# A change to a kernel

A Trainium2 kernel in raw Bass. Each change is traced through the code before it is run; then its result is given, and at the end why.

## The inputs

From the reference program:

~~~python
D_MODEL = 1024
BATCH = 1
SEQ = 512
DEPTH = 1
CHUNK = 64
MIX_WIDTH = D_MODEL
ATTN_WIDTH = MIX_WIDTH // 2
N_HEADS = 8
HEAD_DIM = ATTN_WIDTH // N_HEADS
POOL_WIDTH = MIX_WIDTH - ATTN_WIDTH
POOL_WINDOWS = (2, 4, 8, 16)
N_POOL_GROUPS = len(POOL_WINDOWS)
POOL_GROUP = POOL_WIDTH // N_POOL_GROUPS
IN_WIDTH = 3 * ATTN_WIDTH + N_HEADS + POOL_WIDTH
D_FF = -(-(8 * D_MODEL) // (3 * 256)) * 256
Q_BLOCK = 128
EPS = 1e-6
DEPTH_2 = 2
ROPE_THETA = 500000.0
NORM_EPS = 1e-6
N_MIXERS = 2
DA_HEADS = 8
DA_HEAD_DIM = D_MODEL // (2 * DA_HEADS)
DA_ROT = DA_HEAD_DIM // 4
MLA_HEADS = 16
MLA_Q_RANK = 384
MLA_KV_RANK = 256
MLA_NOPE = 64
MLA_ROPE = 32
MLA_V = 64
FFN_HIDDEN = 2816
CONV_WIDTH = 3
N_DA_LAYERS = (DEPTH_2 + N_MIXERS - 1) // N_MIXERS
N_MLA_LAYERS = DEPTH_2 // N_MIXERS
_drawn_inputs = setup_inputs
def setup_inputs(seed=0):
    out = dict(first_inputs(seed))
    for name, value in second_inputs(seed + 1).items():
        if name != "x":
            out[name + "_2"] = value
    return out
def setup_inputs(seed=0):
    import zlib
    import numpy as np
    out = dict(_drawn_inputs(seed))
    spreads = {}
    factors = {'attn_norm_g_2': 4.182,
     'ffn_norm_g_2': 6.633,
     'da_lam_q1_2': 8.0,
     'da_subln_g_2': 7.915,
     'mla_q_norm_g_2': 21.463,
     'mla_kv_norm_g_2': 23.728,
     'ffn_conv_b_2': 6.418,
     'final_norm_g_2': 32.286}
    for name, (base, spread) in spreads.items():
        noise = np.random.default_rng([zlib.crc32(name.encode()), seed]).standard_normal(out[name].shape)
        drawn = base * np.exp(spread * noise) if base else spread * noise
        out[name] = __import__('jax').numpy.asarray(drawn.astype(out[name].dtype))
    for name, factor in factors.items():
        out[name] = (out[name] * factor).astype(out[name].dtype)
    return out
~~~

## The kernel

This version passes the check below. Parts that the changes do not touch are left out, as marked.

~~~python
from contextlib import ExitStack
import concourse.bass as bass
from concourse import mybir
P = 128
S = 512
D = 1024
SLOT = 1024
FW = 528
EPS = 1e-6
PARTS = (range(0, 4), range(4, 8), range(8, 11))
BIG = float(2.0 ** 100)
F32 = mybir.dt.float32
# ... lines 13 to 16 left out
C_ID, C_MA, C_MC, C_ONE = 0, 128, 256, 384
# ... lines 18 to 23 left out
V_N1, V_N2, V_FG, V_AN, V_FN, V_PS, V_QN, V_KN, V_SL, V_CV = 0, 8, 16, 24, 40, 56, 60, 63, 65, 66
V_END = 66 + 352
LN_EXP = "natural_log_exp_and_others"
NT, NFS, NB, NRAW, NSP = 34, 9, 8, 2, 3
STN = 8
WAIT = "wait"
SIGNALS = {
# ... lines 31 to 37 stand in the diff
    "diag": {"dve": 1}, "over": {"pe": 1}, "over_copy": {"act": 1},
    "tok_qk": {"act": 1}, "tok_q": {"act": 1}, "tok_k": {"act": 1}, "tok_lat": {"act": 1}, "tok_f": {"act": 1},
    "rope": {"pool": 3}, "heads": {"pe": 1},
    "key_row": {"act": 1}, "score": {"pe": 1}, "max": {"dve": 1}, "exp": {"act": 1},
    "p_one": {"dve": 2}, "p_two": {"dve": 4}, "turn": {"pe": 1}, "value": {"pe": 1},
    "o_sq": {"act": 1}, "o_copy": {"act": 1}, "o_scale": {"dve": 1},
    "gate_in": {"dve": 2}, "gate_exp": {"act": 2}, "gate_log": {"dve": 1}, "gate_sum": {"pe": 1},
    "gate_base": {"dve": 1}, "gate_rows": {}, "gate_cq": {"act": 1},
    "scaled": {"dve": 1}, "silu": {"act": 1}, "tap2": {"act": 1}, "tap1": {"dve": 1}, "tap0": {"dve": 1},
    "prod": {"dve": 1}, "u_zero": {"pool": 1}, "window": {"pool": 1}, "ramp": {"pool": 1}, "less": {"dve": 1},
    "fg_cols": {"dve": 1}, "settle": {"dve": 1}, "lam_in": {"dve": 1}, "lam_exp": {"act": 1}, "lam": {"dve": 3},
# ... lines 49 to 53 left out
        self.kind = kind
        for name, value in fields.items():
            object.__setattr__(self, name, value)
class Group:
    done = turned = False
# ... lines 59 to 62 left out
        self.i, self.free, self.ready = i, [], []
class Ring:
    def __init__(self, n):
        self.fr = [Slot(i) for i in range(n)]
    def get(self):
        s = self.fr.pop(0)
        s.ready = []
        return s
    def put(self, s, *done):
        s.free = list(done)
        self.fr.append(s)
class Engine:
    def __init__(self, e):
        self.e, self.past = e, {}
    def wait_ge(self, sem, count):
        if self.past.get(id(sem), 0) < count:
            self.past[id(sem)] = count
            self.e.wait_ge(sem, count)
def counts(items):
    out = []
    for x in items:
        if isinstance(x, list):
            out += counts(x)
        elif x is not None:
            out.append(x)
    return out
LAG = {"pe": 100.0, "act": 40.0, "dve": 40.0, "pool": 120.0}
HIDDEN = {"pe": 0.0, "act": 85.0, "dve": 80.0, "pool": 0.0}
PATIENCE = {"pe": 100.0, "act": 60.0, "dve": 60.0, "pool": 0.0}
def width_of(ap):
    n = 1
    for x in ap.shape[1:]:
        n *= x
    return n
def takes(kind, eng, f):
    def mm(n):
        return max(110.0, n / 2.19)
    def act(n, cols=0):
        return 170.0 + 93.0 * cols + 0.83 * n
    def dve(n):
        return 150.0 + 1.04 * n
# ... lines 104 to 109 stand in the diff
            return 3 * mm(512)
        if kind == "score":
            return (3 if f["gate"] is None else 4) * mm((f["i"] + 1) * P) + 62
        if kind == "value":
            return 3 * sum(mm(n * P) for n in range(1, 5))
        if kind == "turn":
            return 110.0 * (f["i"] + 1)
        if kind == "sums":
            return 450.0 * len(f["xs"])
        return {"gate_sum": 2500.0, "vec": 150.0}.get(kind, 440.0)
    if eng == "act":
        if kind in ("hi", "square"):
            return act(width_of(f["src"]), 0 if isinstance(f["scale"], float) else 1)
        if kind == "exp":
# ... lines 124 to 143 stand in the diff
        return 5000.0 if width_of(f["v1"]) == 256 else 2100.0
    return {"acc": 1595.0, "window": 1250.0, "kpe_copy": 1130.0, "k_zero": 520.0, "ramp": 220.0}.get(kind, 120.0)
def build(nc, a, out):
    with ExitStack() as ctx:
        def sb(name, shape, dt):
            return ctx.enter_context(nc.sbuf_tensor(name, shape, dt))
        def sem(name):
            return ctx.enter_context(nc.semaphore(name))
        XT = sb("XT", [P, 8, S], F32)
        RAW = sb("RAW", [P, NRAW, SLOT], F32)
        WH = sb("WH", [P, NSP, SLOT], F32R)
        WL = sb("WL", [P, NSP, SLOT], F32R)
        CN = sb("CN", [P, C_END], F32)
        RC = sb("RC", [P, 384], F32R)
        VEC = sb("VEC", [P, V_END], F32)
        TOK = sb("TOK", [P, 4, 672], F32)
        FS = sb("FS", [P, NFS, FW], F32)
        R = sb("R", [P, NT, S], F32R)
        KT = sb("KT", [P, 16, S], F32R)
        PT = sb("PT", [P, 2, 20 * P], F32R)
        SM = sb("SM", [P, 640], F32)
        BK = [ctx.enter_context(nc.psum_tensor(f"bk{i}", [P, S], F32)) for i in range(NB)]
        on = {f"{kind}_{eng}": sem(f"{kind}_{eng}") for kind, engs in SIGNALS.items() for eng in engs}
        s_raw = [sem(f"s_raw{i}") for i in range(NRAW)]
        s_x = [sem(f"s_x{i}") for i in range(4)]
        s_id, s_n1, s_cv, s_cn, s_st, s_tri, s_lm, s_c, s_fin = (sem(n) for n in (
            "s_id", "s_n1", "s_cv", "s_cn", "s_st", "s_tri", "s_lm", "s_c", "s_fin"))
        s_out = [sem(f"s_out{i}") for i in range(8)]
        IDN, ONES = CN[:, C_ID:C_ID + P], CN[:, C_ONE:C_ONE + P]
        IDR, MASK_C, MASK_H = RC[:, 0:P], RC[:, P:2 * P], RC[:, 2 * P:3 * P]
        def col(c):
            return VEC[:, c:c + 1]
        steps, made, newest = [], {}, {}
# ... lines 177 to 184 left out
        strands, ready_at, free_at = [], {}, dict.fromkeys(LAG, 0.0)
# ... lines 186 to 204 left out
        def step(kind, **fields):
            return kind, fields
# ... lines 207 to 214 left out
        serial, hot = [0], []
        def spawn(gen, rank=1):
            serial[0] += 1
            strands.append(Strand(gen, (rank, serial[0])))
            return strands[-1]
# ... lines 220 to 248 left out
        tiles, fsl, banks = Ring(NT), Ring(NFS), Ring(NB)
        taken = {"gemm": 0, "one": 0}
        cap = {"gemm": NB, "one": 4, "kept": 0}
        def bank(use="one"):
            while not banks.fr or taken[use] >= cap[use]:
                yield None
            taken[use] += 1
            b = banks.get()
            b.use = use
            return b
        def put_bank(b, *done):
            taken[b.use] -= 1
            banks.put(b, *done)
# ... lines 262 to 271 left out
        def fill(pair, n=0):
            while len(tiles.fr) < 2 + n:
                yield None
            pair.h, pair.l = tiles.get(), tiles.get()
            return pair
        queue = []
        def ticket():
            t = Group()
            queue.append(t)
            return t
        def fill_by(t, pairs):
            while queue[0] is not t:
                yield None
            for p in pairs:
                yield from fill(p, cap["kept"])
            queue.pop(0)
# ... lines 288 to 300 stand in the diff
        def chunk(nk, width, *pieces):
            chunks.append((nk, width, pieces))
        def wap(w, r0, nk, c0, cw):
            return w[r0:r0 + nk * P, c0:c0 + cw].rearrange("(t p) c -> p t c", p=P)
        w_in, w_out = a["w_in"][0], a["w_out"][0]
        w_gate, w_up, w_down = a["w_gate"][0], a["w_up"][0], a["w_down"][0]
# ... lines 307 to 315 stand in the diff
                    chunk(n, 264, (0, wap(w, k * P, n, vo + g * 256, 256)), (256, wap(w, k * P, n, extra, 8)))
            else:
                for k in (0, 4):
                    chunk(4, 256, (0, wap(w, k * P, 4, vo + g * 256, 256)))
        def plan_rows(w, r0, nk):
            for c in (0, 512):
                for k in range(0, nk, 2):
                    chunk(2, 512, (0, wap(w, r0 + k * P, 2, c, 512)))
        def plan_last_rows(w, r0):
            for k in (0, 1):
                chunk(1, 1024, (0, wap(w, r0 + k * P, 1, 0, 1024)))
        def plan_ffn(part, pieces, down):
            for fb in PARTS[part]:
                for k in range(0, 8, 2):
# ... lines 330 to 336 stand in the diff
        plan_rows(w_out, 0, 2)
        chunk(4, 128, (0, a["w_pool"][0].rearrange("g c d -> c g d")))
        plan_rows(w_out, 512, 4)
        plan_last_rows(w_out, 256)
        for part in range(len(PARTS)):
            plan_ffn(part, ((w_gate, 0), (w_up, 0)), w_down)
        for g in range(4):
            plan_qk(qkv, g, 0, 1024)
# ... lines 345 to 352 left out
        for k in range(0, 8, 2):
            chunk(2, 512, (0, wap(m_in, k * P, 2, 0, 512)))
        for k in (0, 4):
            chunk(4, 160, (0, wap(m_in, k * P, 4, 512, 160)))
        for g in range(4):
            chunk(2, 384, (0, wap(uq, 0, 2, g * 384, 384)))
            chunk(1, 384, (0, wap(uq, 256, 1, g * 384, 384)))
            if g == 2:
                plan_rows(m_o, 0, 2)
            chunk(2, 512, (0, wap(ukv, 0, 2, g * 512, 512)))
# ... lines 363 to 367 left out
        landed, lands, w_split, w_low, w_used = [], {}, {}, {}, {}
        raw_cnt = [0] * NRAW
        for n, (nk, width, pieces) in enumerate(chunks):
            raw_cnt[n % NRAW] += 16 * len(pieces)
            landed.append(raw_cnt[n % NRAW])
        at, wires = [0], [0.0]
        def coming(n, t):
            nk, width, _ = chunks[n]
            wires[0] = max(wires[0], t) + nk * width * P * 4 / 190.0
            ready_at[id(s_raw[n % NRAW]), landed[n]] = wires[0] + 2500.0
        def high_weights(which):
            for n in which:
# ... lines 380 to 392 stand in the diff
                    coming(n + NRAW, at_time(lo.dve))
        def weights():
            n = at[0]
            at[0] += 1
            while n not in w_low:
                yield None
            return n, chunks[n][0], w_low[n].dve
        def newest_use():
            return w_used[at[0] - 1]
        def gemm_f(X, nk_total, nm, evict, m0=0):
            bk, k = [None] * nm, 0
            while k < nk_total:
                n, nk, split = yield from weights()
                xs = [X[k + j] for j in range(nk)]
                while any(x.ready is None for x in xs):
                    yield None
                for m in range(nm):
                    if bk[m] is None:
                        bk[m] = yield from bank("gemm")
                    st = yield step("gemm_f", n=n, m=m, bank=bk[m].i, xs=[(x.h.i, x.l.i) for x in xs], start=k == 0,
                                    stop=k + nk == nk_total, after=counts([split, *[x.ready for x in xs], *(bk[m].free if k == 0 else [])]))
# ... lines 414 to 418 left out
        def gemm_t(X, nk_total, width, evict):
            bk, k = [None] * 4, 0
            while k < nk_total:
                n, nk, split = yield from weights()
# ... lines 423 to 425 left out
                for t in range(4):
                    if bk[t] is None:
                        bk[t] = yield from bank("gemm")
                    st = yield step("gemm_t", n=n, t=t, bank=bk[t].i, width=width, xs=[(x.h.i, x.l.i) for x in xs], start=k == 0,
                                    stop=k + nk == nk_total, after=counts([split, *[x.ready for x in xs], *(bk[t].free if k == 0 else [])]))
                    if t == 3:
                        w_used[n] = st.pe
                    if k + nk == nk_total:
                        spawn(evict(t, bk[t], st.pe))
                k += nk
        def root(x, n, inv_d, after):
            v, l, y, c, o = (small(n) for _ in range(5))
            st = yield step("root_in", x=x, v=v, inv_d=inv_d, after=counts(after))
# ... lines 439 to 441 left out
        class Norm:
            rooted = spread = b = None
            shut, uses, squared = False, 0, None
            def __init__(self, g=0, split=True, cols=None, sq_cols=None, bc=True, inv_d=1.0 / D, scaled=False):
                self.inv_d, self.bcast, self.scaled = inv_d, bc, scaled
                self.cols, self.sq_cols, self.g, self.split = cols, sq_cols, g, split
                self.sums = [None, None]
# ... lines 449 to 456 stand in the diff
                    spawn(self.square(f, 1), 2)
# ... lines 458 to 464 stand in the diff
                sq = yield step("square", dst=FS[:, s.i, 0:S], src=XT[:, f, :], scale=sc, after=counts([x_done[f], s.free]))
                self.squared = sq.act
                if self.sums[which] is None:
                    self.sums[which] = (s, sq.act)
                else:
# ... lines 470 to 473 left out
                    st = yield step("acc", acc=FS[:, acc.i, 0:S], x=FS[:, s.i, 0:S], after=counts([before, sq.act]))
                    self.sums[which] = (acc, st.pool)
                    fsl.put(s, st.pool)
                self.whole[which] += 1
            def total(self):
                r = self
                n = 2 if r.sq_cols is not None else 1
# ... lines 481 to 484 left out
                st = yield step("sums", bank=bk.i, xs=[FS[:, s.i, 0:S] for s, _ in accs],
# ... lines 486 to 528 left out
        x_done = [[] for _ in range(8)]
# ... lines 530 to 542 left out
        def last_residual(O, nxt):
            ws, add = [], add_x(nxt)
            for ms in (range(6), range(6, 8)):
                bk = {}
                for k in (0, 1):
                    if len(ws) == k:
                        ws.append((yield from weights()))
                    n, _, split = ws[k]
                    while O[k].ready is None:
                        yield None
                    for m in ms:
                        if k == 0:
                            bk[m] = yield from bank("gemm")
                        st = yield step("gemm_f", n=n, m=m, bank=bk[m].i, xs=[(O[k].h.i, O[k].l.i)], start=k == 0, stop=k == 1,
                                        after=counts([split, O[k].ready, *(bk[m].free if k == 0 else [])]))
                        if k == 1:
                            spawn(add(m, bk[m], st.pe))
                    if m == 7:
                        w_used[n] = st.pe
            for pair in O:
                drop(pair, newest_use())
        def landing(s, t):
            ready_at[id(s), 16] = t
            return (s, 16)
# ... lines 567 to 606 stand in the diff
            put_bank(b, st.act)
            flags.vec = True
        def constants():
            while any(x.ready is None for x in N.X):
                yield None
            yield from vectors(V_N2, 66)
            fsl.put(stg[0], newest["act"])
            yield step("consts", after=[(s_cn, 16)])
            flags.consts = True
            b = yield from bank()
            st = yield step("cvec", bank=b.i, src=FS[0:88, stg[1].i, 0:4 * P], after=counts(b.free))
# ... lines 618 to 630 stand in the diff
        def turn_heads(c0, width, n, after, ups, put):
            b = yield from bank()
            st = yield step("heads", bank=b.i, c0=c0 + n * width, width=width, after=counts([b.free, after]))
            ups.append(st.pe)
            done = yield from put(n, BK[b.i], st.pe)
            put_bank(b, *done)
        def q_tiles(rows, Q):
            def put(n, bank, done):
                lo = yield from split_pair(Q[n], bank[0:rows, :], [done], rows=slice(0, rows))
                return [lo]
            return put
        def k_tiles(base):
            def put(n, bank, done):
                parts, his = [(base + (2 * n + x) * 2, slice(64 * x, 64 * x + 64)) for x in (0, 1)], []
                for i, r in parts:
# ... lines 646 to 652 stand in the diff
        def k_tiles64(base):
            def put(n, bank, done):
                i = base + 2 * n
                while i not in lat.k:
                    yield None
                lo = yield from halves(KT[0:64, i, :], KT[0:64, i + 1, :], bank[0:64, :], [done], None, kfree[i] + kfree[i + 1])
                kready[i] = [lo, lat.k[i]]
                return [lo]
            return put
        def attention(groups, kind, lag):
# ... lines 663 to 667 left out
            state.scored = state.turned = state.headed = 0
            state.halves = {}
            def key_rows(G, h, u):
                while u > state.scored + 2 or not (flags.consts and G.gated) or not tiles.fr:
                    yield None
                ck = tiles.get()
                st = yield step("key_row", dst=R[:, ck.i, :], src=G.ck, head=G.h0 + h, after=counts([ck.free, G.ck_done]))
# ... lines 675 to 741 left out
            def values(n):
# ... lines 743 to 747 left out
                pair = G.O[h if kind == "da" else h // 2]
# ... lines 749 to 762 left out
                O = BK[b.i]
# ... lines 764 to 782 left out
                else:
                    rows = slice(64 * odd, 64 * odd + 64)
# ... lines 785 to 825 left out
        def qkv_group(G, g, N, kind, spent, prior=None, before=None, between=None):
# ... lines 827 to 889 left out
        def gates():
# ... lines 891 to 908 left out
            cut = yield from split_pair(c, BK[b.i][0:8, :], [st.pe], rows=slice(0, 8))
# ... lines 910 to 966 left out
        def mix():
            n, nk, split = yield from weights()
# ... lines 969 to 1040 left out
        def settle(N):
# ... lines 1042 to 1047 left out
        def lam_sums():
            s = yield from fslot()
            emit("lam_load", i=s.i, after=counts(s.free))
            ready_at[id(s_lm), 64] = free_at["dve"] + 4000.0
            ls, subg = small(4), small(1)
            st = yield step("lam_in", i=s.i, ls=ls, after=[(s_lm, 64)])
            fsl.put(s, st.dve)
            st = yield step("lam_exp", ls=ls, after=[st.dve])
            st = yield step("lam", ls=ls, subg=subg, after=[st.act])
            for G in Gs:
                G.nlam, G.subg = ls[:, 3:4], subg
# ... lines 1059 to 1119 left out
        def mla_group(G, g, prior, before):
# ... lines 1121 to 1164 left out
            spawn(turn_in())
            for n in range(4):
                spawn(turn_k(n))
                spawn(turn_q(n))
# ... lines 1169 to 1173 left out
            if g == 3:
                for pair in CX:
                    drop(pair, newest_use())
        fgg = small(8)
        def products():
            cap["gemm"], cap["kept"] = 5, 3
            spawn(gates(), 0)
            yield from qkv_group(A0, 0, N, "fg", False)
            attention([A0, A1], "fg", 2)
            yield from qkv_group(A1, 1, N, "fg", False, A0)
# ... lines 1184 to 1189 stand in the diff
            yield from residual(MX, 4)
            N2 = Norm(g=V_N2)
            spawn(gates_over())
            cap["gemm"] = 6
            yield from last_residual(A1.O, N2)
            st = yield step("fg_cols", dst=fgg, after=[])
            cap["gemm"], cap["kept"] = NB, 0
            last = Group()
            def da_norm():
                last.n = Norm(cols=fgg, sq_cols=VEC[:, V_FG:V_FG + 8])
                return last.n
# ... lines 1201 to 1207 stand in the diff
                prior, before = (Gs[g - 1] if g else A1), (Gs[g - 2] if g > 1 else None)
                yield from qkv_group(Gs[g], g, ND, "da", g == 3, prior, before, first_part() if g == 2 else None)
            for g in (1, 2):
                yield from till(Gs[g])
                yield from residual(Gs[g].O, 2)
            N3 = Norm(g=V_FN)
            cap["gemm"] = 6
            yield from last_residual(Gs[3].O, N3)
            cap["gemm"] = NB
# ... lines 1217 to 1221 left out
            cap["gemm"] = 5
            for f in range(5):
                spawn(turn_lat(f), 0)
            spawn(latents(), 0)
            spawn(kpe(), 0)
            yield from gemm_t(NM.X, 8, 512, ev_lat(NM, 0, 512))
            yield from gemm_t(NM.X, 8, 160, ev_lat(NM, 512, 160))
# ... lines 1229 to 1255 left out
        def one_out(NL, t, c, g):
            b = yield from bank()
            st = yield step("out_turn", t=t, c=c, bank=b.i, after=counts([b.free, *x_done[4 * c:4 * c + 4]]))
            o = yield from fslot()
            st = yield step("out_scale", dst=FS[:, o.i, 0:S], bank=b.i, r=NL.r[:, t:t + 1], g=FS[:, g.i, 0:S],
                            after=counts([st.pe, o.free, NL.rooted]))
            put_bank(b, st.dve)
            emit("out_store", t=t, c=c, src=FS[:, o.i, 0:S], after=[st.dve])
            fsl.put(o, (s_out[2 * t + c], 16))
        spawn(products(), 3)
        run()
        assert at[0] == len(chunks)
        def sync_program(e):
            w = Engine(e)
            def load(n):
                nk, width, pieces = chunks[n]
                dst = RAW[:, n % NRAW, 0:nk * width].rearrange("p (t c) -> p t c", c=width)
                for o, src in pieces:
                    e.dma_start(dst[:, :, o:o + src.shape[2]], src).then_inc(s_raw[n % NRAW], 16)
            x = a["x"][0]
            xq = x.rearrange("(t p) c -> p t c", p=P)
# ... lines 1277 to 1284 stand in the diff
            for name in ("norm1_g", "norm2_g", "final_g", "attn_norm_g_2", "ffn_norm_g_2", "pool_scale", "mla_q_norm_g_2",
                         "mla_kv_norm_g_2", "da_subln_g_2"):
                v = a[name].rearrange("(t p) -> t p", p=P) if name == "final_g" else a[name].rearrange("l (t p) -> (l t) p", p=P)
                if r0:
                    e.dma_start(FS[r0:r0 + v.shape[0], stg[0].i, 0:P], v).then_inc(s_st, 16)
                r0 += v.shape[0]
# ... lines 1291 to 1297 left out
            for st in steps:
                if st.kind == "load":
                    w.wait_ge(*st.of.dve)
                    load(st.n)
# ... lines 1302 to 1307 left out
                elif st.kind == "gate_rows":
                    for done in st.after:
                        w.wait_ge(*done)
                    for r0, src, dst in st.rows:
                        e.dma_start(FS[r0:29 + r0:4, dst, 0:S], R[0:8, src, :].bitcast(F32)).then_inc(s_c, 16)
# ... lines 1313 to 1317 left out
                elif st.kind == "fin_load":
                    for done in st.after:
                        w.wait_ge(*done)
                    for c in (0, 1):
                        src = a["final_norm_g_2"][512 * c:512 * c + 512].partition_broadcast(P)
                        e.dma_start(FS[:, st.at[c], 0:S], src).then_inc(s_fin, 16)
# ... lines 1324 to 1330 left out
        def tensor_program(e):
# ... lines 1332 to 1339 left out
            for st in steps:
                k = st.kind
                if k == "gemm_f":
                    for done in st.after:
                        w.wait_ge(*done)
                    nk, width, _ = chunks[st.n]
                    m, top = st.m * P, len(st.xs) - 1
                    wh, wl = (x[:, st.n % NSP, 0:nk * width].rearrange("p (t c) -> p t c", c=width) for x in (WH, WL))
                    for j, (xh, xl) in enumerate(st.xs):
                        mm = three(BK[st.bank][:, :], wh[:, j, m:m + P], wl[:, j, m:m + P], R[:, xh, :], R[:, xl, :],
                                   st.start and j == 0, st.stop and j == top)
                    mm.then_inc(on["gemm_f_pe"], 1)
                elif k == "gemm_t":
                    for done in st.after:
                        w.wait_ge(*done)
                    nk, width, _ = chunks[st.n]
                    t, top = slice(st.t * P, st.t * P + P), len(st.xs) - 1
                    wh, wl = (x[:, st.n % NSP, 0:nk * width].rearrange("p (t c) -> p t c", c=width) for x in (WH, WL))
                    dst = BK[st.bank][:, 0:st.width]
                    for j, (xh, xl) in enumerate(st.xs):
                        e.matmul(dst, R[:, xh, t], wh[:, j, :], start=st.start and j == 0, stop=False)
                        e.matmul(dst, R[:, xl, t], wh[:, j, :], start=False, stop=False)
                        mm = e.matmul(dst, R[:, xh, t], wl[:, j, :], start=False, stop=st.stop and j == top)
                    mm.then_inc(on["gemm_t_pe"], 1)
                elif k == "mix":
                    for done in st.after:
# ... lines 1366 to 1371 stand in the diff
                    for t in range(4):
                        mm = turn(BK[st.bank][:, t * P:t * P + P], st.src[t])
                    mm.then_inc(on["x_turn_pe"], 1)
                elif k == "vec":
                    for done in st.after:
                        w.wait_ge(*done)
                    turn(BK[st.bank][:, 0:st.hi], st.src, CN[0:st.hi, C_ID:C_ID + st.hi]).then_inc(on["vec_pe"], 1)
                elif k == "cvec":
# ... lines 1380 to 1382 left out
                    for n in range(4):
                        mm = turn(BK[st.bank][:, 88 * n:88 * n + 88], st.src[:, n * P:n * P + P], CN[0:88, C_ID:C_ID + 88])
                    mm.then_inc(on["cvec_pe"], 1)
# ... lines 1386 to 1388 left out
                elif k == "sums":
                    for done in st.after:
                        w.wait_ge(*done)
                    for n, x in enumerate(st.xs):
                        for t in range(4):
                            mm = e.matmul(BK[st.bank][:, 4 * n + t:4 * n + t + 1], x[:, t * P:t * P + P], ONES[:, 0:1],
                                          start=True, stop=True)
                    mm.then_inc(on["sums_pe"], 1)
                elif k == "over":
                    for done in st.after:
                        w.wait_ge(*done)
                    for t in range(4):
                        mm = e.matmul(BK[st.bank][:, t * P:t * P + P], ONES, st.src[:, t * P:t * P + P], start=True, stop=True)
                    mm.then_inc(on["over_pe"], 1)
                elif k == "heads":
                    for done in st.after:
                        w.wait_ge(*done)
                    for t in range(4):
                        mm = turn(BK[st.bank][0:st.width, t * P:t * P + P], TOK[:, t, st.c0:st.c0 + st.width])
                    mm.then_inc(on["heads_pe"], 1)
# ... lines 1409 to 1421 left out
                elif k == "turn":
                    for done in st.after:
                        w.wait_ge(*done)
                    for j in range(st.i + 1):
                        o = (st.i - j if st.odd else j) * P
                        mm = turn(BK[st.bank][:, o:o + P], st.src[:, j * P:j * P + P])
                    mm.then_inc(on["turn_pe"], 1)
                elif k == "value":
                    for done in st.after:
                        w.wait_ge(*done)
                    for j, (vh, vl, o) in enumerate(st.vs):
                        g0, n = (5 * (3 - j) if st.odd else 6 * j + 1) * P, (4 - j) * P
                        mm = three(BK[st.bank][:, j * P:S], R[:, vh, o:o + P], R[:, vl, o:o + P], PT[:, 0, g0:g0 + n],
                                   PT[:, 1, g0:g0 + n], j == 0, j == 3)
                    mm.then_inc(on["value_pe"], 1)
                elif k == "gate_sum":
# ... lines 1438 to 1440 left out
                    for n in range(4):
                        mm = e.matmul(BK[st.bank][0:8, n * P:S], st.lf[:, 8 * n:8 * n + 8], st.tri[:, 0:S - n * P],
                                      start=n == 0, stop=n == 3)
                    mm.then_inc(on["gate_sum_pe"], 1)
                elif k == "out_turn":
                    for done in st.after:
                        w.wait_ge(*done)
                    for f in range(4):
                        mm = turn(BK[st.bank][:, f * P:f * P + P], XT[:, 4 * st.c + f, st.t * P:st.t * P + P])
                    mm.then_inc(on["out_turn_pe"], 1)
        def vector_program(e):
# ... lines 1452 to 1454 left out
            for st in steps:
# ... lines 1456 to 1462 left out
                elif k == "lo":
                    for done in st.after:
                        w.wait_ge(*done)
                    high = st.high.bitcast(F32)
                    if st.scale is None:
                        e.tensor_tensor(st.dst, st.src, high, ALU.subtract).then_inc(on["lo_dve"], 1)
                    else:
                        times_add(st.dst, st.src, st.scale, high, ALU.mult, ALU.subtract).then_inc(on["lo_dve"], 1)
                elif k == "add":
                    for done in st.after:
                        w.wait_ge(*done)
                    e.tensor_tensor(XT[:, st.m, :], BK[st.bank][:, :], XT[:, st.m, :], ALU.add).then_inc(on["add_dve"], 1)
                elif k == "x_copy_v":
                    for done in st.after:
                        w.wait_ge(*done)
                    e.tensor_copy(XT[:, st.f, :], BK[st.bank][:, :]).then_inc(on["x_copy_v_dve"], 1)
# ... lines 1479 to 1483 left out
                elif k == "root_in":
                    for done in st.after:
                        w.wait_ge(*done)
                    e.tensor_scalar(st.v, st.x, st.inv_d, EPS, ALU.mult, ALU.add).then_inc(on["root_in_dve"], 1)
                elif k == "root_out":
# ... lines 1489 to 1494 left out
                    e.tensor_scalar(st.c, st.c, -0.5, 1.5, ALU.mult, ALU.add).then_inc(on["root_out_dve"], 1)
# ... lines 1496 to 1519 left out
                elif k == "max":
                    for done in st.after:
                        w.wait_ge(*done)
                    e.tensor_reduce(st.dst, st.src, AX.X, ALU.max, negate=True).then_inc(on["max_dve"], 1)
# ... lines 1524 to 1529 left out
                elif k == "p_two":
# ... lines 1531 to 1538 left out
                    times_add(st.p1, st.p1, st.rz[:, 0:1], st.p2, ALU.mult, ALU.add).then_inc(on["p_two_dve"], 1)
# ... lines 1540 to 1543 left out
                elif k == "gate_in":
# ... lines 1545 to 1548 left out
                    e.tensor_tensor(z3, f3, st.bf.unsqueeze(1).to_broadcast([P, 4, 8]), ALU.add).then_inc(on["gate_in_dve"], 1)
# ... lines 1550 to 1555 left out
                elif k == "gate_base":
                    for done in st.after:
                        w.wait_ge(*done)
                    e.tensor_scalar(st.dst, XT[:, 0, :], 0.0, CN[:, st.c:st.c + 1], ALU.mult, ALU.add).then_inc(on["gate_base_dve"], 1)
# ... lines 1560 to 1563 left out
                elif k == "tap1":
                    for done in st.after:
                        w.wait_ge(*done)
                    times_add(st.dst, st.src, st.c, st.dst, ALU.mult, ALU.add).then_inc(on["tap1_dve"], 1)
                elif k == "tap0":
                    for done in st.after:
                        w.wait_ge(*done)
                    times_add(st.dst, st.src, st.c, st.dst, ALU.mult, ALU.add).then_inc(on["tap0_dve"], 1)
# ... lines 1572 to 1581 left out
                elif k == "settle":
                    for done in st.after:
                        w.wait_ge(*done)
                    times_add(XT[:, st.f, :], XT[:, st.f, :], col(V_FG + st.f), st.bc, ALU.mult, ALU.mult).then_inc(on["settle_dve"], 1)
# ... lines 1586 to 1592 left out
                elif k == "lam":
# ... lines 1594 to 1597 left out
                    e.tensor_scalar(st.ls[:, 3:4], st.ls[:, 2:3], -0.2, None, ALU.add).then_inc(on["lam_dve"], 1)
                    e.tensor_scalar(st.subg, col(V_SL), 0.8, None, ALU.mult).then_inc(on["lam_dve"], 1)
# ... lines 1600 to 1614 left out
        def scalar_program(e):
# ... lines 1616 to 1620 left out
            e.dma_start(FS[0:8, stg[0].i, 0:P], a["norm1_g"].rearrange("l (t p) -> (l t) p", p=P)).then_inc(s_n1, 16)
            e.preload_act_table_set(LN_EXP)
            for at_step, st in enumerate(steps):
                k = st.kind
                if k == "whi":
                    nk, width, _ = chunks[st.n]
                    r, s, m = st.n % NRAW, st.n % NSP, nk * width
                    w.wait_ge(s_raw[r], landed[st.n])
# ... lines 1629 to 1631 left out
                elif k == "hi":
                    for done in st.after:
                        w.wait_ge(*done)
                    e.activation(st.dst, st.src, ACT.Copy, scale=st.scale).then_inc(on["hi_act"], 1)
                elif k == "x_copy_a":
                    for done in st.after:
                        w.wait_ge(*done)
                    e.activation(XT[:, st.f, :], BK[st.bank][:, :], ACT.Copy).then_inc(on["x_copy_a_act"], 1)
                elif k == "vec":
                    w.wait_ge(*st.pe)
                    e.activation(VEC[:, st.lo:st.hi], BK[st.bank][:, st.lo:st.hi], ACT.Copy).then_inc(on["vec_act"], 1)
# ... lines 1643 to 1651 left out
                elif k == "square":
                    for done in st.after:
                        w.wait_ge(*done)
                    e.activation(st.dst, st.src, ACT.Square, scale=st.scale).then_inc(on["square_act"], 1)
                elif k == "root_exp":
# ... lines 1657 to 1660 left out
                    e.activation(st.y, st.l, ACT.Exp, scale=-0.5).then_inc(on["root_exp_act"], 1)
# ... lines 1662 to 1665 left out
                elif k == "tok_qk":
# ... lines 1667 to 1669 left out
                    e.activation(TOK[:, st.t, 256:512], BK[st.bank][:, 256:512], ACT.Copy, scale=st.rk).then_inc(on["tok_qk_act"], 1)
                elif k == "tok_q":
                    for done in st.after:
                        w.wait_ge(*done)
                    e.activation(TOK[:, st.t, 0:384], BK[st.bank][:, 0:384], ACT.Copy, scale=st.r).then_inc(on["tok_q_act"], 1)
                elif k == "tok_k":
# ... lines 1676 to 1678 left out
                    e.activation(dst, st.src, ACT.Copy, scale=st.r).then_inc(on["tok_k_act"], 1)
                elif k == "tok_lat":
# ... lines 1681 to 1683 left out
                    e.activation(dst, BK[st.bank][:, 0:st.width], ACT.Copy, scale=st.r).then_inc(on["tok_lat_act"], 1)
                elif k == "tok_f":
                    for done in st.after:
                        w.wait_ge(*done)
                    e.activation(st.dst, st.src, ACT.Copy, scale=st.r).then_inc(on["tok_f_act"], 1)
                elif k == "key_row":
# ... lines 1690 to 1692 left out
                    e.activation(st.dst, st.src, ACT.Copy, scale=sel).then_inc(on["key_row_act"], 1)
                elif k == "exp":
                    for done in st.after:
                        w.wait_ge(*done)
                    e.activation(st.dst, st.src, ACT.Exp, scale=1.0, bias=st.bias, accum_out=st.z).then_inc(on["exp_act"], 1)
# ... lines 1698 to 1701 left out
                elif k == "o_copy":
                    for done in st.after:
                        w.wait_ge(*done)
                    e.activation(st.dst, BK[st.bank][:, :], ACT.Copy, scale=st.scale).then_inc(on["o_copy_act"], 1)
                elif k == "gate_exp":
                    for done in st.after:
                        w.wait_ge(*done)
                    e.activation(st.e1, st.e1, ACT.Exp, scale=-1.0).then_inc(on["gate_exp_act"], 1)
# ... lines 1710 to 1721 left out
                elif k == "tap2":
                    for done in st.after:
                        w.wait_ge(*done)
                    e.activation(st.dst, st.src, ACT.Identity, scale=st.scale, bias=st.bias).then_inc(on["tap2_act"], 1)
# ... lines 1726 to 1739 left out
        def gpsimd_program(e):
            w = Engine(e)
            before = None
            for st in steps:
                k = st.kind
                if k == "k_zero":
                    e.memset(KT[st.lo:st.lo + 64, st.i, :].bitcast(F32), 0.0).then_inc(on["k_zero_pool"], 1)
# ... lines 1747 to 1751 left out
                elif k == "acc":
                    for done in st.after:
                        w.wait_ge(*done)
                    e.tensor_tensor(st.acc, st.acc, st.x, ALU.add).then_inc(on["acc_pool"], 1)
                elif k == "rope":
# ... lines 1757 to 1765 left out
                    e.tensor_tensor(st.v2, st.v2, st.t1, ALU.add).then_inc(on["rope_pool"], 1)
# ... lines 1767 to 1770 left out
                elif k == "window":
                    for done in st.after:
                        w.wait_ge(*done)
                    e.tensor_tensor(st.dst, st.x, st.y, ALU.add).then_inc(on["window_pool"], 1)
# ... lines 1775 to 1778 left out
                elif k == "kpe_copy":
# ... lines 1780 to 1782 left out
                    e.tensor_copy(KT[64:96, st.i:st.i + 2, :], KT[64:96, 0:2, :].bitcast(F32)).then_inc(on["kpe_copy_pool"], 1)
# ... lines 1784 to 1836 left out
~~~

## The check

Each version is built for the chip and then run in the instruction-level simulator with its race detector on. The run must end, and the outputs must be finite and agree with the reference within bounds. A version can fail by a data race, a semaphore race, a deadlock, NaN or inf, wrong values, a read of memory that it has not written, or a refusal by the build. The simulator fills memory that was never written with NaN and refuses most reads of bytes that still belong to an earlier tile. The race detector takes semaphore waits and drains, with what follows from them, as order. Queue order serves between TensorE's matmuls and transposes, except in the row-tile case below; on another engine it does not order a compute instruction's write after an earlier compute instruction's read, whatever the distance. It also counts as data races, when nothing orders them, two engines on one PSUM bank and 32-partition quadrant, reads included; two matmuls from different row tiles of one tiling mode into one bank and quadrant; and two Pool instructions in which different Q7 cores both read or both write the same 16 partitions, the cores being counted from each operand's start partition. A wait on an engine's compute instruction covers its earlier compute instructions. Most reads of SBUF or PSUM bytes last written under another tensor's name are refused, padding included.

## Change 1, to the kernel above

~~~diff
--- before.py
+++ after.py
@@ -31,7 +31,7 @@
     "load": {}, "tri_load": {}, "bf_load": {}, "lam_load": {}, "fin_load": {}, "out_store": {},
     "whi": {"act": 1}, "wlo": {"dve": 1}, "hi": {"act": 1}, "lo": {"dve": 1},
     "gemm_f": {"pe": 1}, "gemm_t": {"pe": 1}, "mix": {"pe": 1}, "add": {"dve": 1},
-    "x_turn": {"pe": 1}, "x_copy_a": {"act": 1}, "x_copy_v": {"dve": 1},
+    "warm": {"pe": 1}, "x_turn": {"pe": 1}, "x_copy_a": {"act": 1}, "x_copy_v": {"dve": 1},
     "vec": {"pe": 1, "act": 1}, "cvec": {"pe": 1, "act": 1}, "consts": {"act": 1}, "k_zero": {"pool": 1},
     "square": {"act": 1}, "acc": {"pool": 1}, "sums": {"pe": 1}, "root_in": {"dve": 1}, "root_exp": {"act": 2}, "root_out": {"dve": 4},
     "eighth": {"dve": 1}, "both_in": {"dve": 2}, "both_out": {"dve": 2},
@@ -104,6 +104,8 @@
     if eng == "pe":
         if kind == "gemm_f":
             return 3 * len(f["xs"]) * mm(512)
+        if kind == "warm":
+            return mm(512)
         if kind == "gemm_t":
             return 3 * len(f["xs"]) * mm(f["width"])
         if kind == "mix":
@@ -124,20 +126,24 @@
             return act(width_of(f["src"]), 1) + 290
         if kind == "tok_lat":
             return act(f["width"], 1)
-        return {"whi": 1060.0, "tap2": 805.0, "silu": 625.0, "tok_qk": 890.0, "tok_q": 584.0, "tok_k": 482.0, "o_copy": 683.0,
+        if kind == "whi":
+            return 210.0 + 0.83 * f["m"]
+        return {"tap2": 805.0, "silu": 625.0, "tok_qk": 890.0, "tok_q": 584.0, "tok_k": 482.0, "o_copy": 683.0,
                 "key_row": 710.0, "root_exp": 450.0, "lat_sq": 660.0, "consts": 510.0, "vec": 220.0, "cvec": 470.0, "tok_f": 270.0,
                 "gate_exp": 500.0, "lam_exp": 210.0}.get(kind, 600.0)
     if eng == "dve":
         if kind == "lo":
             n = width_of(f["src"])
-            return dve(n) if f["scale"] is None else 1.45 * dve(n) if f["src"].shape[0] == P and n == S else 1.1 * dve(n)
+            return dve(n) if f["scale"] is None else 1.45 * dve(n) if f["from_x"] else 1.1 * dve(n)
         if kind == "max":
             return dve(width_of(f["src"]))
         if kind == "p_one":
             return 190.0 + 230 + 0.54 * width_of(f["p"])
         if kind == "p_two":
             return 420.0 + 440 + 1.55 * width_of(f["p1"])
-        return {"wlo": 1273.0, "add": 682.0, "tap1": 743.0, "tap0": 743.0, "settle": 745.0, "diag": 880.0, "root_in": 165.0,
+        if kind == "wlo":
+            return 175.0 + 1.07 * f["m"]
+        return {"add": 682.0, "tap1": 743.0, "tap0": 743.0, "settle": 745.0, "diag": 880.0, "root_in": 165.0,
                 "root_out": 760.0, "both_in": 370.0, "both_out": 370.0, "eighth": 170.0, "lam_in": 500.0, "lam": 500.0,
                 "gate_in": 400.0, "gate_log": 190.0, "kv_mean": 170.0, "q_root": 170.0, "fg_cols": 160.0}.get(kind, 690.0)
     if kind == "rope":
@@ -288,13 +294,13 @@
         def drop(pair, *done):
             tiles.put(pair.h, *done)
             tiles.put(pair.l, *done)
-        def halves(dst_h, dst_l, src, after, scale=None, free=()):
+        def halves(dst_h, dst_l, src, after, scale=None, free=(), from_x=False):
             hi = yield step("hi", dst=dst_h, src=src, scale=1.0 if scale is None else scale, after=counts([*after, *free]))
-            lo = yield step("lo", dst=dst_l, src=src, high=dst_h, scale=scale, after=[hi.act])
+            lo = yield step("lo", dst=dst_l, src=src, high=dst_h, scale=scale, from_x=from_x, after=[hi.act])
             return lo.dve
-        def split_pair(pair, src, after, scale=None, rows=slice(0, P)):
+        def split_pair(pair, src, after, scale=None, rows=slice(0, P), from_x=False):
             h, l = pair.h, pair.l
-            lo = yield from halves(R[rows, h.i, :], R[rows, l.i, :], src, after, scale, h.free + l.free)
+            lo = yield from halves(R[rows, h.i, :], R[rows, l.i, :], src, after, scale, h.free + l.free, from_x)
             pair.ready = [lo]
             return lo
         chunks = []
@@ -307,9 +313,11 @@
         qkv, da_o = a["da_w_qkv_2"][0], a["da_w_o_2"][0]
         m_in, uq, ukv, m_o = a["mla_w_in_2"][0], a["mla_w_uq_2"][0], a["mla_w_ukv_2"][0], a["mla_w_o_2"][0]
         up2, dn2 = a["ffn_w_up_2"], a["ffn_w_down_2"]
-        def plan_qk(w, g, qo, ko):
-            for k in range(0, 8, 2):
-                chunk(2, 512, (0, wap(w, k * P, 2, qo + g * 256, 256)), (256, wap(w, k * P, 2, ko + g * 256, 256)))
+        def plan_qk(w, g, qo, ko, nks=(2, 2, 2, 2)):
+            k = 0
+            for n in nks:
+                chunk(n, 512, (0, wap(w, k * P, n, qo + g * 256, 256)), (256, wap(w, k * P, n, ko + g * 256, 256)))
+                k += n
         def plan_v(w, g, vo, extra):
             if extra:
                 for k, n in ((0, 3), (3, 3), (6, 2)):
@@ -330,7 +338,7 @@
                     chunk(2, 512, *[(256 * n, wap(w, k * P, 2, o + 256 * fb, 256)) for n, (w, o) in enumerate(pieces)])
             plan_rows(down, PARTS[part][0] * 256, 2 * len(PARTS[part]))
         for g in (0, 1):
-            plan_qk(w_in, g, 0, 512)
+            plan_qk(w_in, g, 0, 512, (2, 2, 2, 2) if g else (1, 1, 2, 2, 2))
             plan_v(w_in, g, 1024, 1536 if g == 0 else 0)
         for k in range(0, 8, 2):
             chunk(2, 512, (0, wap(w_in, k * P, 2, 1544, 512)))
@@ -380,13 +388,13 @@
                 while n >= NSP and n - NSP not in w_used or n >= NRAW and n not in lands:
                     yield None
                 free = [w_used[n - NSP]] if n >= NSP else []
-                w_split[n] = yield step("whi", n=n, after=[(s_raw[n % NRAW], landed[n]), *free])
+                w_split[n] = yield step("whi", n=n, m=chunks[n][0] * chunks[n][1], after=[(s_raw[n % NRAW], landed[n]), *free])
         def low_weights(which):
             for n in which:
                 while n not in w_split:
                     yield None
                 st = w_split[n]
-                lo = w_low[n] = yield step("wlo", n=n, after=[st.act])
+                lo = w_low[n] = yield step("wlo", n=n, m=chunks[n][0] * chunks[n][1], after=[st.act])
                 if n + NRAW < len(chunks):
                     emit("load", n=n + NRAW, of=lo)
                     lands[n + NRAW] = True
@@ -449,8 +457,8 @@
                 self.whole = [0, 0]
                 self.X = [Pair() for _ in range(8)] if split else []
                 spawn(self.total(), 0)
-            def feed(self, f):
-                if self.split:
+            def feed(self, f, made=False):
+                if self.split and not made:
                     spawn(self.make(f))
                 spawn(self.square(f, 0), 2)
                 if self.sq_cols is not None:
@@ -458,7 +466,7 @@
             def make(self, f):
                 yield from fill(self.X[f])
                 sc = self.cols[:, f:f + 1] if self.cols is not None else col(self.g + f)
-                yield from split_pair(self.X[f], XT[:, f, :], x_done[f], sc)
+                yield from split_pair(self.X[f], XT[:, f, :], x_done[f], sc, from_x=True)
             def square(self, f, which):
                 sc = 1.0 if which == 0 else self.sq_cols[:, f:f + 1]
                 s = yield from fslot()
@@ -567,40 +575,51 @@
         stg = [fsl.get() for _ in range(2)]
         xs2 = [fsl.get() for _ in range(4)]
         k_zeros = [emit("k_zero", lo=64 if hh % 2 == 0 else 0, i=s * 8 + hh * 2 + x).pool
-                   for s in range(2) for hh in range(4) for x in range(2)]
+                   for s in range(2) for hh in (1, 0, 3, 2) for x in range(2)]
         kfree = [[k_zeros[-1]] for _ in range(16)]
         kready = [None] * 16
         tok_free = []
         assert [x.i for x in xs2] == list(range(xs2[0].i, xs2[0].i + 4))
         for q in range(4):
-            landing(s_x[q], (5000.0, 8500.0, 12000.0, 13500.0)[q])
-        coming(0, 1700.0)
-        coming(1, 5500.0)
+            landing(s_x[q], (5000.0, 7800.0, 9300.0, 10800.0)[q])
+        landing(s_n1, 4000.0)
+        coming(0, 0.0)
+        coming(1, 0.0)
+        ready_at[id(s_raw[0]), landed[0]], ready_at[id(s_raw[1]), landed[1]] = 5700.0, 6400.0
+        wires[0] = 9000.0
         N = Norm(g=V_N1, scaled=True)
         flags = Group()
         flags.consts = flags.vec = flags.conv = False
+        def warm():
+            st, i = None, 2
+            b = yield from bank("gemm")
+            while not made.get("gemm_t_pe", 0):
+                st = yield step("warm", bank=b.i, i=i, after=[k_zeros[0]])
+            kfree[i].append(st.pe)
+            put_bank(b, st.pe)
         def x_in(f):
             c = f // 4
-            while c and not flags.vec:
-                yield None
             b = yield from bank()
             src = [TOK[:, t, f * P:f * P + P] if c == 0 else FS[:, xs2[t].i, (f - 4) * P:(f - 3) * P] for t in range(4)]
-            st = yield step("x_turn", bank=b.i, src=src, after=counts([b.free, (s_x[f // 2], 16)]))
+            turned = yield step("x_turn", bank=b.i, src=src, after=counts([b.free, (s_x[f // 2], 16)]))
             if f < 4:
-                tok_free.append(st.pe)
+                tok_free.append(turned.pe)
             if f == 7:
                 for x in xs2:
-                    fsl.put(x, st.pe)
-            if f % 2:
-                st = yield step("x_copy_a", f=f, bank=b.i, after=[st.pe])
-                x_done[f] = [st.act]
-            else:
-                st = yield step("x_copy_v", f=f, bank=b.i, after=[st.pe])
-                x_done[f] = [st.dve]
-            put_bank(b, *x_done[f])
+                    fsl.put(x, turned.pe)
+            spawn(x_copy(f, b, turned.pe))
             while not flags.vec:
                 yield None
-            N.feed(f)
+            yield from fill(N.X[f])
+            cut = yield from split_pair(N.X[f], BK[b.i][:, :], [turned.pe], col(V_N1 + f))
+            while not x_done[f]:
+                yield None
+            put_bank(b, cut, *x_done[f])
+            cap["one"] = 4
+        def x_copy(f, b, turned):
+            st = yield step("x_copy_a" if f % 2 else "x_copy_v", f=f, bank=b.i, after=[turned])
+            x_done[f] = [st.act if f % 2 else st.dve]
+            N.feed(f, made=True)
         def vectors(lo, hi):
             b = yield from bank()
             st = yield step("vec", bank=b.i, src=FS[0:hi, stg[0].i, 0:P], lo=lo, hi=hi, after=counts([b.free, (s_n1 if lo == 0 else s_st, 16 if lo == 0 else 128)]))
@@ -618,13 +637,15 @@
             put_bank(b, st.act)
             fsl.put(stg[1], st.act)
             flags.conv = True
+        spawn(vectors(0, V_N2), 0)
+        spawn(warm(), 4)
+        cap["one"] = 3
         for f in range(8):
-            spawn(x_in(f), 0)
-        spawn(vectors(0, V_N2), 0)
+            spawn(x_in(f), 0 if f < 2 else 0.6)
         spawn(constants(), 1)
-        spawn(high_weights(range(1)), 0)
-        spawn(low_weights(range(1)), 0)
-        hot += [spawn(high_weights(range(1, len(chunks))), 2), spawn(low_weights(range(1, len(chunks))), 2)]
+        spawn(high_weights(range(2)), 0)
+        spawn(low_weights(range(2)), 0)
+        hot += [spawn(high_weights(range(2, len(chunks))), 2), spawn(low_weights(range(2, len(chunks))), 2)]
         ptfree = [[], []]
         ST = small(STN * 8)
         kset = [0]
@@ -646,7 +667,7 @@
                     st = yield step("hi", dst=KT[r, i, :], src=bank[r, :], scale=1.0, after=counts([done, kfree[i], kfree[i + 1]]))
                     his.append(st.act)
                 for (i, r), hi in zip(parts, his):
-                    st = yield step("lo", dst=KT[r, i + 1, :], src=bank[r, :], high=KT[r, i, :], scale=None, after=[hi])
+                    st = yield step("lo", dst=KT[r, i + 1, :], src=bank[r, :], high=KT[r, i, :], scale=None, from_x=False, after=[hi])
                     kready[i] = [st.dve]
                 return [st.dve]
             return put
@@ -1184,6 +1205,7 @@
             yield from gemm_f(N.X, 8, 4, ev_pool(N))
             N.free_x(newest_use())
             N.shut = True
+            spawn(lam_sums())
             yield from till(A0)
             yield from residual(A0.O, 2)
             yield from mix()
@@ -1201,7 +1223,6 @@
             yield from ffn(N2, value_plain, da_norm)
             ND = last.n
             spawn(settle(ND))
-            spawn(lam_sums())
             cap["gemm"] = 5
             attention(Gs, "da", 3)
             for g in range(4):
@@ -1277,8 +1298,8 @@
             second = FS[:, xs2[0].i:xs2[0].i + 4, :]
             e.dma_start(TOK[:, :, 0:256], xq[:, :, 0:256]).then_inc(s_x[0], 16)
             load(0)
+            load(1)
             e.dma_start(TOK[:, :, 256:512], xq[:, :, 256:512]).then_inc(s_x[1], 16)
-            load(1)
             e.dma_start(second[:, :, 0:256], xq[:, :, 512:768]).then_inc(s_x[2], 16)
             e.dma_start(second[:, :, 256:512], xq[:, :, 768:1024]).then_inc(s_x[3], 16)
             r0 = 0
@@ -1366,6 +1387,10 @@
                         w.wait_ge(*done)
                     wh, wl = (x[:, st.n % NSP, st.m * P:st.m * P + P] for x in (WH, WL))
                     three(BK[st.bank][:, :], wh, wl, R[:, st.x[0], :], R[:, st.x[1], :], True, True).then_inc(on["mix_pe"], 1)
+                elif k == "warm":
+                    for done in st.after:
+                        w.wait_ge(*done)
+                    e.matmul(BK[st.bank][:, :], KT[0:64, st.i, 0:P], KT[0:64, st.i, :], start=True, stop=True).then_inc(on["warm_pe"], 1)
                 elif k == "x_turn":
                     for done in st.after:
                         w.wait_ge(*done)
~~~

### Trace

1. The hunks, in order.
 - `SIGNALS` gains `"warm": {"pe": 1}`, so there is a new semaphore `warm_pe`.
 - `takes` gets new time estimates for `warm`, `whi`, `lo` and `wlo`, reading fields `m` and `from_x`.
 - `halves` and `split_pair` carry `from_x`.
 - `plan_qk` takes `nks`; group 0 is cut (1,1,2,2,2).
 - `high_weights` and `low_weights` pass `m`.
 - `Norm.feed` gains `made`; `make` passes `from_x=True`.
 - The k_zero order becomes hh = 1,0,3,2, and the landing estimates change.
 - New `warm` strand: one "gemm" bank, reads `KT[0:64, 2, :]`.
 - `x_in` is rewritten: `split_pair` now reads the PSUM bank, and `x_copy` becomes its own strand on the same bank.
 - Spawn order and ranks change, with `cap["one"] = 3` at first; two initial weight chunks instead of one.
 - `lo` in `k_tiles` gets `from_x=False`.
 - `lam_sums` is spawned earlier.
 - `load(1)` moves before the second x quarter.
 - The TensorE program gets the `warm` branch.

2. Estimates and fields. `takes` reads `f["from_x"]` for `lo`. The printed `lo` emitters are `halves` and `k_tiles`, and both supply it. `whi` and `wlo` get `m = nk * width`, at most 1024. These numbers move the schedule only.

3. Chunk plan. Group 0 has nk = 1,1,2,2,2, totalling 8, with k = 0,1,2,4,6. `wap(w, k*P, n, ...)` gives rows 0-127, 128-255, 256-511, 512-767, 768-1023. Width 512 with nk 1 occupies 512 of the 1024-element slot. `gemm_t` adds `nk` per trip and stops at 8. `landed` is counted from `pieces`, two per chunk, so 32 for each of chunks 0 and 1. No overrun here.

4. `load(0)`, `load(1)`. NRAW is 2, so these go to RAW slots 0 and 1 with separate semaphores `s_raw0` and `s_raw1`. Moving load(1) ahead of another DMA changes no count. Chunk 2 is emitted after `wlo` of chunk 0 through `emit("load", n=n + NRAW, of=lo)`. The ranges `range(2)` and `range(2, len(chunks))` cover every chunk once.

5. `warm`: is its input written? The first k_zero is s=0, hh=1, x=0. hh is odd, so `lo=0`, and `i = 0*8 + 2 + 0 = 2`. It clears `KT[0:64, 2, :]`. The matmul reads exactly `KT[0:64, 2, 0:P]` and `KT[0:64, 2, :]`, waiting `after=[k_zeros[0]]`. Output is 128 x 512 fp32, one bank, with K = 64 on both operands. The bytes are there before the read.

6. `warm`: is the later overwrite ordered? `k_tiles` writes index 2 for x=1 in rows 64:128, not rows 0:64. Rows 0:64 belong to `k_tiles64`, which takes `kfree`, and `kfree[2]` receives `st.pe`. By then TensorE has issued many later matmuls that other engines have waited on. The bank goes back with `st.pe`.

7. `warm`: does its bank starve the gemm? `cap["gemm"]` is 5 in `products`. Warm holds 1 and `gemm_t` takes 4, which is 5. The loop ends once `made["gemm_t_pe"]` is nonzero, which needs only the first `gemm_t` step. With `cap["one"]` at its first value, 3, the caps total 1 + 4 + 3 = 8 banks; once the first `x_in` sets it to 4 they add to 9, and `bank` then waits until a holder returns one. So warm's bank is not likely to starve the gemm.

8. Bank deadlock at the start. `x_in` now holds its bank while `not flags.vec`, and `vectors(0, V_N2)` needs a "one" bank to set that flag. If three `x_in` strands took the three banks first, the build would stick. `vectors` is spawned ahead of them at rank 0, so it has the lowest key among these contenders. The strand picker is left out; with keys `(rank, serial)` the vector strand gets its bank first. After it returns the bank, each `x_in` finishes without another's help. `fill(N.X[f])` needs 2 of 34 tiles each, 16 in all.

9. `x_in`, bank readers. For f = 0 (c = 0), `turned` is `x_turn` on TensorE into bank b. Then `spawn(x_copy(f, b, turned.pe))`. f is even, so `x_copy_v`, with `after=[turned]`, runs on VectorE:
 `e.tensor_copy(XT[:, st.f, :], BK[st.bank][:, :])`.
 Meanwhile `split_pair(N.X[f], BK[b.i][:, :], [turned.pe], col(V_N1 + f))` emits `hi`, whose `after` is `counts([turned.pe, *h.free, *l.free])`. On the first use of the tiles those free lists hold nothing. `hi` runs on ScalarE:
 `e.activation(st.dst, st.src, ACT.Copy, scale=st.scale)` with src the same whole bank.

10. Is there any order between those two? Both wait for the same TensorE event. Neither names the other: `x_copy_v` has no ScalarE event in `after`, and `hi` has no VectorE event. The check `while not x_done[f]` comes after `cut` and feeds only `put_bank`. In the old code a single engine read the bank, and `make` then split from XT after `x_done[f]`; that wait has gone with the rewrite.

11. Could a transitive wait order them? ScalarE waits on `x_copy_v` for f=0 in `square`, through `x_done[0]`. `square` is fed by `x_copy`, has rank 2, and cannot be ready before the copy ends, while `hi` is ready as soon as `x_turn` ends, at rank 0. So `hi` is expected ahead of `square(0)` on ScalarE. In the other direction, VectorE would have to wait on that `hi` before the copy; `lo` does wait on it, but the copy is ready a whole `hi` earlier. A delay in `flags.vec` is not expected to hide it: `s_n1` is estimated at 4000 and x quarter 0 at 5000. The same pattern recurs at f = 2, 4, 6.

12. Odd f. `x_copy_a` and `hi` are both on ScalarE, while `lo` on VectorE reads the bank after `hi`. If the copy is queued before `hi`, the wait covers it; if after, `lo` and `x_copy_a` overlap. A second possible conflict.

13. Does reading alone count? The Trainium skill's PSUM page states that ScalarE read with VectorE read on one bank and quadrant raises the collision error, with wrong data for readers. Both accesses cover all four quadrants. By contrast, in `k_tiles` the ScalarE `hi` of rows 64:128 and VectorE `lo` of rows 0:64 sit in different quadrants.

14. Operand legality of the new reads. `lo` has PSUM src, SBUF `high` and a per-partition scalar from VEC: one PSUM tensor, which is allowed. `col(V_N1 + f)` is written by `vec` on ScalarE before `hi` in that queue's emission order; the exact wait is in unseen lines.

15. `lam_sums` earlier. `lam` reads `col(V_SL)`, written by `vec` for V_N2..66 on ScalarE, in the `constants` strand, which needs only N.X ready. `lam` waits on `lam_exp`, a ScalarE instruction expected later in that queue. `Gs` and its consumers are partly left out. Nothing fails in what is printed.

16. Weighing. The unordered ScalarE and VectorE reads of one bank for even f are met in the first microseconds, and no printed wait separates them. An unseen dependency added by `emit` is the only way out, and nothing printed suggests it. The startup bank and tile contention is less likely to fail. The forecast is a data race, a PSUM bank conflict between `x_copy_v` and `hi`.

Verdict before the run: it fails with a data race (chance of passing: 12 in 100).

### Result

The version failed with a data race.

~~~text
PsumBankConflict: PSUM bank conflict (core 0): Activation READ(bk1) and the earlier DVE READ(bk1) both use PSUM bank 1, partitions 0-31, and nothing orders them: the earlier instruction is DVE instruction #1 and engine Activation is only synchronized with DVE instructions through #0.
Prior Instruction I-11063 : DVE TensorCopy wait:S[x_turn_pe]>=1 out=[dt.float32@XT_set:[[4096, 128], [1, 512]]] in=[dt.float32@bk1_set:[[512, 128], [1, 512]]]  update:S[x_copy_v_dve]++1
Current Instruction I-15179 : ACT Activation wait:S[x_turn_pe]>=1 out=[dt.float32r@R_set+6144:[[17408, 128], [1, 512]]] in=[dt.float32@bk1_set:[[512, 128], [1, 512]], 0, dt.float32@VEC_set:[[418, 128], [1, 1]], 0] func=ActivationFunctionType.Copy  update:S[hi_act]++1
~~~

## Trying a fix

Steps 9 and 10 found this fault: I-11063 is `x_copy_v` on DVE and I-15179 the `hi` of `split_pair`, both reading bk1 behind only `x_turn_pe` >= 1. Passing `cut` to `x_copy` orders every copy behind `hi` and `lo`, closing step 12's odd case too.

~~~diff
--- before.py
+++ after.py
@@ -608,9 +608,9 @@
                 for x in xs2:
                     fsl.put(x, turned.pe)
-            spawn(x_copy(f, b, turned.pe))
             while not flags.vec:
                 yield None
             yield from fill(N.X[f])
             cut = yield from split_pair(N.X[f], BK[b.i][:, :], [turned.pe], col(V_N1 + f))
+            spawn(x_copy(f, b, cut))
             while not x_done[f]:
                 yield None
~~~

`lo` waits for `hi`, and the copy on either engine now waits for `lo`, so the bank's three reads are ordered; `put_bank` still frees it after both. The new risk is that `N.X[f]` becomes ready before `x_done[f]` is filled, which matters if a left-out strand takes `x_done` without waiting. The sums need all squares, so this is unlikely. A second fault in the `warm` or `lam_sums` lines could still show. Chance of passing: 75 in 100.

The patched version passed the check.

The run confirms that waiting on `cut` removes the reported conflict without exposing another; it was not run on a chip. The patch cures the fault and keeps the split from PSUM, but gives up the copy's overlap with `hi` and `lo`. The odd case was not tested alone. "The sums need all squares" rests on left-out lines of `total`, so it was likely, not recounted. No other printed place needs mending.

## Why change 1 failed

The deciding rule, in the check's text and the Trainium skill's PSUM page, is that two engines on one bank and quadrant must be ordered, reads included. Before the change the copy was the bank's sole reader, and `make` split from XT after `x_done[f]`. On hardware, reads that overlap raise the collision error and mostly get wrong data; the two can overlap, since one event releases both.

The trace in hindsight. The verdict was right, and steps 9 and 10 decided it. The message settles step 16's doubt about "An unseen dependency added by `emit`": none ordered this pair.

Step 15 is false in saying that `constants` "needs only N.X ready". `vectors(V_N2, 66)` also takes a bank, and its turn waits for `s_st` at 128, which is eight loads of 16. Step 8 is false in saying that each `x_in` "finishes without another's help": `while not x_done[f]` waits for the separate `x_copy` strand, which sets `x_done[f]`. That strand takes no bank, so the verdict rested on neither.

Step 12's second conflict, `lo` against `x_copy_a` for odd f, is not in the message; the patched version orders it through `cut` as well. Steps 8, 14 and 15 leaned partly on left-out lines.

To carry over. When a change lets a second engine read a PSUM bank and quadrant, check that waits, direct or through other instructions, order it against the other engine's reads; a shared wait on the producing matmul gives no order between two engines that read one bank and quadrant.
